# A change to a kernel

A Trainium2 kernel in raw Bass. Each change is traced through the code before it is run; then its result is given, and at the end why.

## The inputs

From the reference program:

~~~python
D_MODEL = 1024
BATCH = 1
SEQ = 512
DEPTH = 1
DEC_BATCH = 8
DEC_SEQ = 1
PAST_LEN = 2048
PAGE_SIZE = 128
N_HEADS = 8
HEAD_DIM = 128
N_KV_HEADS = 2
Q_GROUP = N_HEADS // N_KV_HEADS
ATTN_WIDTH = N_HEADS * HEAD_DIM
IDX_HEADS = 16
IDX_DIM = 64
TOPK_MAX = 256
Q_BLOCK = 128
D_INNER = 2 * D_MODEL
SSM_HEAD_DIM = 64
SSM_HEADS = D_INNER // SSM_HEAD_DIM
SSM_GROUPS = 8
HEADS_PER_GROUP = SSM_HEADS // SSM_GROUPS
D_STATE = 128
CONV_W = 4
CONV_DIM = D_INNER + 2 * SSM_GROUPS * D_STATE
CHUNK = 128
D_FF = -(-(-(-8 * D_MODEL // 3)) // 256) * 256
EPS = 1e-6
SPLIT_SIZES = (ATTN_WIDTH, N_KV_HEADS * HEAD_DIM, N_KV_HEADS * HEAD_DIM,
               IDX_HEADS * IDX_DIM, IDX_DIM, IDX_HEADS,
               D_INNER, CONV_DIM, SSM_HEADS, D_MODEL, D_MODEL)
D_IN_PROJ = (ATTN_WIDTH + 2 * N_KV_HEADS * HEAD_DIM + IDX_HEADS * IDX_DIM + IDX_DIM + IDX_HEADS
             + D_INNER + CONV_DIM + SSM_HEADS + 2 * D_MODEL)
F32 = jnp.float32
~~~

The reference program's inputs, by name, type and shape:

~~~text
x_prompt: float32 [1, 512, 1024]
x_sample: float32 [8, 1, 1024]
cache_k: float32 [1, 160, 128, 2, 128]
cache_v: float32 [1, 160, 128, 2, 128]
cache_idx_k: float32 [1, 160, 128, 64]
state_ssm: float32 [1, 8, 32, 64, 128]
state_conv: float32 [1, 8, 3, 4096]
page_table: int32 [8, 16]
norm1_w: float32 [1, 1024]
w_in: float32 [1, 1024, 10864]
idx_ln_w: float32 [1, 64]
idx_ln_b: float32 [1, 64]
conv_w: float32 [1, 4, 4096]
conv_b: float32 [1, 4096]
dt_bias: float32 [1, 32]
a_log: float32 [1, 32]
d_skip: float32 [1, 32]
ssm_norm_w: float32 [1, 2048]
w_attn_br: float32 [1, 1024, 1024]
w_ssm_br: float32 [1, 2048, 1024]
w_out: float32 [1, 1024, 1024]
norm2_w: float32 [1, 1024]
w_ffn_gate: float32 [1, 1024, 2816]
w_ffn_up: float32 [1, 1024, 2816]
w_ffn_down: float32 [1, 2816, 1024]
normf_w: float32 [1024]
~~~

## The kernel

This version passes the check below. Parts that the changes do not touch are left out, as marked.

~~~python
from contextlib import ExitStack
import concourse.bass as bass
from concourse import mybir
from concourse.alu_op_type import AluOpType as ALU
ACT = mybir.ActivationFunctionType
AX = mybir.AxisListType
# ... lines 7 to 12 stand in the diff
NB = 8
T = SEQ + NB
TH = T // 2
KT = D // P
# ... lines 17 to 19 left out
PAST = 2048
PAGE = 128
NPG = PAST // PAGE
NG = 8
NS = 128
# ... lines 25 to 27 left out
TOPK = 256
TOPK_P = 128
EPS = 1e-6
LOW = -3.0e38
MASK = -1.0e30
OPEN = 1
# ... lines 34 to 41 left out
NK = 1043
# ... lines 43 to 50 left out
def build(nc, x_prompt, x_sample, cache_k, cache_v, cache_idx_k, state_ssm, state_conv, page_table,
# ... lines 52 to 56 left out
    with ExitStack() as ctx:
        def sb(name, shape, dt=F32):
            return ctx.enter_context(nc.sbuf_tensor(name, shape, dt))
        sems = {}
        def S(name):
            if name not in sems:
                sems[name] = ctx.enter_context(nc.semaphore(name))
            return sems[name]
# ... lines 65 to 67 left out
        work = sb("work", [P, 16384])
        ssm_o = sb("ssm_o", [P, 16, T])
        ring = sb("ring", [P, NSLOT, KT, 2 * P])
        cst = sb("cst", [P, NK])
# ... lines 72 to 79 left out
        ps = ctx.enter_context(nc.psum_tensor("ps", [P, 8, 512], F32))
        ident, ones = cst[:, K_ID:K_ID + P], cst[:, K_ONE:K_ONE + P]
        blk64, tri, cbias = cst[:, K_BLK:K_BLK + P], cst[:, K_TRI:K_TRI + P], cst[:, K_CB:K_CB + P]
# ... lines 83 to 105 left out
        smp, k1 = W(keep, PAST + 1)
        sel_idx, k1 = W(k1, TOPK)
        small, k1 = W(k1, T)
        dtT = small[0:32, :]
        acT, k1 = W(k1, T)
# ... lines 111 to 132 left out
        drelu, at = W(at, 16)
# ... lines 134 to 137 left out
        dsc, at = W(at, NB * 2 * 8)
# ... lines 139 to 164 left out
        PB = [(4, 0), (4, 128), (4, 256), (5, 0), (5, 128), (5, 256), (6, 0), (6, 128), (6, 256), (6, 384)]
        amx = sb("amx", [P, 4])
        anm = sb("anm", [P, 4])
        asum = sb("asum", [P, 4])
        rt = sb("rt", [P, 5])
# ... lines 170 to 176 stand in the diff
        def R(off, *shape):
# ... lines 178 to 188 left out
        st, sa = W(sa, 2, NB, NS)
        Y, sa = W(sa, 2, T)
        th, sa = W(sa, 2, T)
        thz, sa = W(sa, 2, T)
        sqg, sa = W(sa, 2, T)
# ... lines 194 to 210 left out
        def G(*shape):
            nonlocal so
            n = 1
            for d in shape:
                n *= d
            v = smallg[:, so:so + n]
            so += n
            if len(shape) == 2:
                v = v.rearrange("p (a b) -> p a b", b=shape[1])
            if len(shape) == 3:
                v = v.rearrange("p (a b c) -> p a b c", b=shape[1], c=shape[2])
            return v
        cw = G(24)
        dtg, atg = G(4, 4), G(4, 4)
        sct = G(4, 24)
# ... lines 226 to 233 stand in the diff
        KV, da = W(da, 2, 16, 256)
# ... lines 235 to 240 left out
        pos, da = W(da, 16)
# ... lines 242 to 272 left out
        sq2s[0] = sq2s[1] = [sq2[:, 0, :], sq2[:, 1, :]]
# ... lines 274 to 279 stand in the diff
        GM_SLOTS = [0, 1, 2, 5]
# ... lines 281 to 295 left out
        SUMS_MIX, SUMS_XN, SUMS_HID = 0, 16, 32
# ... lines 297 to 303 stand in the diff
        POS_READ, LROW_READY, DEXP_DONE, PTD_READY = 1, 2, 3, 4
# ... lines 305 to 345 left out
        def load(sp, slot, src, freed=None, col=0):
# ... lines 347 to 386 left out
        def root_norm(act, e, n):
            act.wait_ge(S("norm_summed"), e + 1)
            for rows, cols in ((P, slice(0, 4)), (NB, slice(4, 5))):
                act.activation(rt[0:rows, cols], ps[0:rows, 6, cols], ACT.Sqrt, scale=1.0 / n,
                               bias=eps[0:rows, 0:1]).then_inc(S("norm_root"), 1)
# ... lines 392 to 414 left out
        def rms_dve(v, i, e, w_col):
            recip_norm(v, e)
            v.wait_ge(S("norm_copied"), 2 * e + 2)
            for k in range(KT):
                v.scalar_tensor_tensor(xn[:, k, :], xT[:, k, :], vec[:, w_col + k:w_col + k + 1], rbcs[i],
# ... lines 420 to 426 stand in the diff
            sp.sem_inc(S("sout_out"), OPEN)
            sp.dma_start(cst[:, 0:2 * P], consts[:, 0:2 * P]).then_inc(S("ident_in"), 16)
# ... lines 429 to 435 stand in the diff
                r += n
            sp.dma_start(tapload, conv_w[0].rearrange("i (n p) -> (i n) p", p=P)).then_inc(S("vecs_in"), 16)
            with nc.allow_non_contiguous_dma(reason="a few small vectors"):
                for i, v in enumerate((dt_bias, a_log)):
                    sp.dma_start(hvec[0:32, i:i + 1], v[0].rearrange("(p o) -> p o", o=1)).then_inc(S("vecs_in"), 16)
                for i, v in enumerate((idx_ln_w, idx_ln_b)):
                    for h in range(2):
                        sp.dma_start(ilv[64 * h:64 * h + 64, i:i + 1],
                                     v[0].rearrange("(p o) -> p o", o=1)).then_inc(S("vecs_in"), 16)
                sp.dma_start(dskload[0:2, 0:16], d_skip[0].rearrange("(j k) -> k j", k=2)).then_inc(S("vecs_in"), 16)
# ... lines 446 to 455 left out
                load(sp, 3 + s, w_block(w_in, (3 + s) * 256), N_QKV + 2 * s + 2)
# ... lines 457 to 467 stand in the diff
            sp.wait_ge(S("kvtok_copied"), 5)
# ... lines 469 to 493 left out
            def store_state(g):
                sp.wait_ge(S("state_new"), 2 * g + 2)
                for j in range(2):
                    sp.dma_start(ssm_sample[0].rearrange("b (j h) p n -> (h p) j b n", h=2)[
                        :, bass.ds(2 * g + j, 1)].rearrange("p o b n -> p (o b) n"), st[:, j]).then_inc(S("state_out"), 16)
            def store_conv(g):
                sp.wait_ge(S("ctok_ready"), g + 1)
                for o, c, n in ((0, 256 * g, 256), (256, DI + P * g, P), (384, DI + NG * P + P * g, P)):
                    sp.dma_start(conv_prompt[0, 0][:, bass.ds(c, n)], ctok[0:3, o:o + n]).then_inc(S("ctok_out"), 16)
                    sp.dma_start(conv_sample[0, :, 2, :][:, bass.ds(c, n)], ctok[3:11, o:o + n]).then_inc(S("ctok_out"), 16)
            def store_prompt_state(g):
                sp.wait_ge(S("sout_ready"), g + 1)
                sp.dma_start(ssm_prompt[0, 0].rearrange("h p n -> (h p) n").rearrange("(j q) n -> q j n", q=P)[
                    :, bass.ds(2 * g, 2)], sout).then_inc(S("sout_out"), 16)
            for _ in group_weights(0):
# ... lines 509 to 516 stand in the diff
            load_conv(0)
# ... lines 518 to 520 left out
            def group_io(g, more, last=False):
# ... lines 522 to 529 left out
                if not last:
                    sp.wait_ge(S("state_out"), 32 * g + 32)
# ... lines 532 to 544 left out
            def load_sbr(it, freed):
                load(sp, SBR_SLOTS[it][0], w_block(w_ssm_br, it * 256), freed[0])
                load(sp, SBR_SLOTS[it][1], w_block(w_ssm_br, it * 256, k0=D), freed[1])
# ... lines 548 to 553 stand in the diff
            sp.wait_ge(S("h_done"), 4 * NG)
# ... lines 555 to 560 stand in the diff
            for it in range(4):
# ... lines 562 to 578 left out
            for p in range(1, 4):
                for i, slot in enumerate(DOWN_SLOTS[p % 2]):
                    load_after(sp, Q_DOWN - 1 if p == 1 else Q_DOWN + p - 2, slot,
                               w_block(w_ffn_down, 256 * p, k0=D * i, kt=(8, 8, 6)[i]))
            for b in range(4):
                sp.wait_ge(S("y_ready"), 2 * b + 2)
# ... lines 585 to 591 stand in the diff
            sp.wait_ge(S("sout_out"), 16 * NG + OPEN)
        @block.tensor
        def _(pe):
# ... lines 595 to 609 left out
            def decode_scores(pe):
# ... lines 611 to 646 left out
            pe.sem_inc(S("idx_done"), TILE)
            for name in ("dec_done", "p_turned", "o_done", "logits_done"):
                pe.sem_inc(S(name), OPEN)
            pe.wait_ge(S("ident_in"), 16)
            for b in range(4):
# ... lines 652 to 654 left out
                for k in range(KT):
                    mm = pe.transpose(ps[:, 2 * (b % 2) + k // 4, (k % 4) * P:(k % 4 + 1) * P],
                                      xtok[:, b, k * P:(k + 1) * P], ident)
                mm.then_inc(S("x_turned"), 1)
            pe.wait_ge(S("xs_in"), 16)
            for k in range(KT):
                mm = pe.transpose(ps[:, 5, k * NB:(k + 1) * NB], xstok[0:NB, k * P:(k + 1) * P], ident[0:NB, 0:NB])
# ... lines 662 to 669 stand in the diff
                      stop=True).then_inc(S("tensor_mark"), 1)
# ... lines 671 to 680 left out
            pe.transpose(ps[0:NPG, 6, 0:NB], pgf[0:NB, 0:NPG], ident[0:NB, 0:NB]).then_inc(S("tensor_mark"), 1)
# ... lines 682 to 717 left out
            for b in range(5):
                n, bank = (P, 5 + b % 2) if b < 4 else (NB, 5)
# ... lines 720 to 724 left out
            def group_tile(g, i, k0=0, k1=KT):
                s, j = i // 2, i % 2
                if k0:
                    pass
                elif i == 2:
                    pe.wait_ge(S("bc_in"), 32 * g + 32)
                elif j == 0:
                    pe.wait_ge(w_in_slot[s], 16 * (g + F_SSM[s]) + 16)
                dense(pe, 6 * g + N_SSM + i, j, block_of(s, j), xns, k0=k0, k1=k1)
# ... lines 734 to 741 left out
            def values(i, kv):
                for b in range(4):
                    pe.wait_ge(S("p_ready"), 4 * i + b + 1)
                    for c in range(b + 1):
                        n = AT[b] // P + c
                        bank, col = PB[n]
# ... lines 748 to 777 left out
            def step_aux(g, prev):
# ... lines 779 to 782 left out
                for i in range(4):
                    mm = pe.transpose(ps[0:11, 5, i * P:(i + 1) * P], raw[:, i, SEQ:SEQ + 11], ident)
                mm.then_inc(S("ctok_done"), 1)
                for i in range(4):
                    mm = pe.transpose(ps[:, 4, i * 24:(i + 1) * 24], scl[:, i * P:(i + 1) * P], ident[0:24, 0:24])
                if prev:
# ... lines 789 to 794 stand in the diff
            def step_turn(g, prev):
                pe.wait_ge(S("ctok_ready"), g + 1)
                pe.wait_ge(S("silu_done"), 4 * g + 3)
                for c in range(4):
                    pe.transpose(ps[:, 5, c * P:(c + 1) * P], xc[:, 2, c * P:(c + 1) * P], ident)
# ... lines 800 to 823 left out
            def step_y(g, c):
# ... lines 825 to 835 left out
                                  start=False, stop=True)
# ... lines 837 to 847 stand in the diff
                if prev:
                    spread_norm(pe, g)
                step_turn(g, prev)
                D(2)
                step_decode(g)
# ... lines 853 to 860 stand in the diff
                    D(5, 5, 8)
                step_y(g, 2)
                step_y(g, 3)
                if not more:
# ... lines 865 to 871 stand in the diff
                group(g, True, True)
            group(NG - 1, True, False)
# ... lines 874 to 879 stand in the diff
            def sbr(it, j):
# ... lines 881 to 883 left out
                dense(pe, SBR_TILES[it] + j, j, block_of(slots[0], j) + block_of(slots[1], j),
# ... lines 885 to 895 stand in the diff
            pe.wait_ge(S("norm_copied"), 2 * NG + 2)
            pe.wait_ge(S("decode_read"), POS_READ)
            pe.wait_ge(S("vector_mark"), QK_NEW_READY)
            pe.matmul(ps[0:64, 7, TOPK:TOPK + 1], qk_new.rearrange("p b h -> p (b h)"), ones[:, 0:1],
# ... lines 900 to 985 left out
            def head(q, sums=None):
# ... lines 987 to 1045 left out
        def _(act):
# ... lines 1047 to 1130 left out
            for b in range(5):
                n, bank = (P, 5 + b % 2) if b < 4 else (NB, 5)
                act.wait_ge(S("kv_turned"), b + 1)
                act.activation(kvtok[0:n, b, :], ps[0:n, bank, :], ACT.Copy).then_inc(S("kvtok_copied"), 1)
            with act.Fori(0, NH // 2) as k:
                for i in (2 * k, 2 * k + 1):
                    for b in range(4):
                        act.wait_ge(S("neg_max"), 4 * i + b + 1)
                        l = lg[:, AT[b]:AT[b] + EXT[b]]
                        act.activation(l, l, ACT.Exp, scale=SCALE, bias=anm[:, b:b + 1],
                                       accum_out=asum[:, b:b + 1]).then_inc(S("exp_done"), 1)
# ... lines 1142 to 1150 left out
            def tile_in(g, i):
# ... lines 1152 to 1158 left out
                else:
                    j = i - 4
                    z = ssm_o[:, bass.ds(2 * g + j, 1), :].rearrange("p o (h t) -> p (o h) t", h=2)
                    act.activation(two(thz[:, j, :]), tile_out(j), ACT.Tanh, scale=0.5).then_inc(S("thz_ready"), 1)
                    act.activation(z, tile_out(j), ACT.Copy, scale=0.5).then_inc(S("dense_read"), 1)
            def gate_ahead(i):
                if i < 2:
                    act.wait_ge(S("ctok_done"), NG)
# ... lines 1167 to 1176 stand in the diff
                    act.wait_ge(S("y_done"), 4 * g)
                abc = decays[c % 2]
                for r in range(4):
                    act.activation(M2[:, c % 2, r * P:(r + 1) * P], abc[:, r * P:(r + 1) * P], ACT.Relu, scale=-1.0,
                                   bias=atg[:, c, r:r + 1]).then_inc(S("E_relu"), 1)
                act.activation(Cx2[:, c % 2, :], abc, ACT.Exp).then_inc(S("abc_read"), 1)
                act.wait_ge(S("E_relu"), 16 * g + 4 * c + 4)
                act.activation(M2[:, c % 2, :], M2[:, c % 2, :], ACT.Exp, scale=-1.0).then_inc(S("E_ready"), 1)
                if c < 2 or more:
                    act.wait_ge(S("abc_read"), 4 * g + c + 1)
# ... lines 1187 to 1191 left out
            def group(g, prev, more):
                for i in range(4):
                    act.wait_ge(S("cw_ready"), 3 * g + 3)
                    act.activation(xc[:, i, 0:SEQ], raw[:, i, 0:SEQ], ACT.Identity, scale=cw[:, 5 * i:5 * i + 1],
                                   bias=cw[:, 5 * i + 4:5 * i + 5]).then_inc(S("tap0"), 1)
# ... lines 1197 to 1255 left out
            act.wait_ge(S("sout_out"), 16 * NG - 16 + OPEN)
            act.activation(sout, ps[:, 4, P:3 * P].rearrange("p (j n) -> p j n", n=P), ACT.Copy).then_inc(S("sout_ready"), 1)
            def gate_tile(n, j, free):
# ... lines 1259 to 1261 left out
                act.activation(two(gate[:, j, :]), tile_out(j), ACT.Tanh, scale=0.5).then_inc(S("dense_read"), 1)
            def sbr(it, j):
                act.wait_ge(S("dense_done"), SBR_TILES[it] + 1 + j)
                if it:
# ... lines 1266 to 1276 stand in the diff
            for b in range(NB):
# ... lines 1278 to 1282 left out
            act.wait_ge(S("tensor_mark"), LK_TURNED)
            act.activation(lrow[0:64, :], ps[0:64, 7, 0:TOPK + 1], ACT.Copy).then_inc(S("decode_read"), 1)
            act.wait_ge(S("vector_mark"), DMAX_READY)
            act.activation(lrow[0:64, :], lrow[0:64, :], ACT.Exp, scale=SCALE, bias=dmax,
                           accum_out=dsum).then_inc(S("decode_read"), 1)
# ... lines 1288 to 1325 left out
            for i in range(11):
# ... lines 1327 to 1334 left out
                for j in range(2):
# ... lines 1336 to 1338 left out
                    act.activation(gate[:, j, :], h[j], ACT.Tanh, scale=0.5).then_inc(S("gate_read"), 1)
# ... lines 1340 to 1348 left out
                    act.activation(dst[:, h * 512:(h + 1) * 512], ps[0:n, 2 * (b % 2) + h, :], ACT.Copy).then_inc(S("y_ready"), 1)
# ... lines 1350 to 1356 stand in the diff
            for b in range(5):
                v.wait_ge(S("norm_squared"), b + 1)
                dst, src = (sqsum[:, b * P:(b + 1) * P], sqx[b % 2]) if b < 4 else (sqsum[:, SEQ:T], sqxs)
                v.tensor_reduce(dst, src.rearrange("p k t -> p t k"), AX.X, ALU.add).then_inc(S("squares_added"), 1)
# ... lines 1361 to 1365 left out
            chain = Chain(v, S("dt_steps"))
# ... lines 1367 to 1434 left out
            for b in (1, 2, 3):
                d = sc[:, X0[b] + b * P:X0[b] + (b + 1) * P]
                v.scalar_tensor_tensor(d, cbias, -LOW / -MASK, d, ALU.mult, ALU.add).then_inc(S("sc_ready"), 1)
            v.wait_ge(S("sc_ready"), 3)
# ... lines 1439 to 1445 stand in the diff
                    v.wait_ge(S("dec_done"), OPEN + 2 * k + o + 1)
                    v.wait_ge(S("dsc_ready"), OPEN + 2 * k + o)
                    v.scalar_tensor_tensor(drs.rearrange("p (a h) -> p a h", h=IH),
                                           ps[:, 6 + o, 0:P].rearrange("p (a h) -> p a h", h=IH), 0.0,
                                           wbc[:, bass.ds(k, 1), :].broadcast_to((P, 8, IH)),
                                           ALU.max, ALU.mult).then_inc(S("drs_done"), 1)
                    v.wait_ge(S("drs_done"), OPEN + 2 * k + o + 1)
                    v.tensor_reduce(dsc[:, bass.ds(16 * k + 8 * o, 8)], drs.rearrange("p (a h) -> p a h", h=IH),
                                    AX.X, ALU.add).then_inc(S("dsc_ready"), 1)
            def prompt_round(r):
                for b in (1, 2, 3):
                    v.wait_ge(S("top_cut"), OPEN + 3 * r)
                    v.sem_inc(S("pad"), 1)
# ... lines 1459 to 1461 left out
                    v.sem_inc(S("pad"), 1)
# ... lines 1463 to 1475 left out
            with v.Fori(0, NH) as i:
                for b in range(4):
                    if b == 0:
                        v.wait_ge(S("p_turned"), OPEN + 4 * i)
                    v.wait_ge(S("logits_done"), OPEN + 4 * i + b + 1)
                    v.sem_inc(S("pad"), 1)
                    mask = cbias if b == 0 else sc[:, X0[b]:X0[b] + EXT[b]]
                    v.tensor_tensor_reduce(lg[:, AT[b]:AT[b] + EXT[b]], ps[:, b, 0:EXT[b]], mask, 1.0, LOW,
                                           ALU.add, ALU.max, amx[:, b:b + 1]).then_inc(S("logits_read"), 1)
                    v.wait_ge(S("logits_read"), OPEN + 4 * i + b + 1)
# ... lines 1486 to 1492 left out
            v.wait_ge(S("o_done"), OPEN + NH)
# ... lines 1494 to 1516 stand in the diff
                    v.wait_ge(S("dense_read"), 6 * g + N_SSM + 5 + j)
                    z = ssm_o[:, bass.ds(2 * g + j, 1), :].rearrange("p o t -> p (o t)")
# ... lines 1519 to 1525 left out
            def group(g, prev, more):
                if prev:
                    v.wait_ge(S("abc_read"), 4 * g)
                    v.wait_ge(S("Y_ready"), 2 * g)
# ... lines 1530 to 1535 stand in the diff
                        for i in (2 * pair, 2 * pair + 1):
                            v.wait_ge(S("tap%d" % (t - 1)), 4 * g + i + 1)
                            v.scalar_tensor_tensor(xc[:, i, 0:SEQ], raw[:, i, t:t + SEQ], cw[:, 5 * i + t:5 * i + t + 1],
                                                   xc[:, i, 0:SEQ], ALU.mult,
# ... lines 1540 to 1552 stand in the diff
                for c in range(2):
                    v.tensor_tensor(xdt[:, 2 * c:2 * c + 2, :].rearrange("p c (r q) -> p c r q", q=64),
                                    ps[:, 6 + c, :].rearrange("p (c r q) -> p c r q", r=4, q=64),
                                    dtg[:, 2 * c:2 * c + 2, :].unsqueeze(3).broadcast_to((P, 2, 4, 64)),
                                    ALU.mult).then_inc(S("xdt_ready"), 1)
                v.wait_ge(S("wexp_ready"), g + 1)
                v.wait_ge(S("xdt_ready"), 2 * g + 2)
# ... lines 1560 to 1566 stand in the diff
                v.wait_ge(S("bcast_done"), 2 * g + 1)
                for j in range(2):
# ... lines 1569 to 1575 left out
                    v.tensor_tensor(st[:, j], st[:, j], t2, ALU.add).then_inc(S("state_new"), 1)
                v.wait_ge(S("bcast_done"), 2 * g + 2)
                for j in range(2):
# ... lines 1579 to 1581 left out
                    v.tensor_tensor(t2, ps[:, 4:6, :].rearrange("p k (b n) -> p (k b) n", n=NS), st[:, j],
                                    ALU.mult).then_inc(S("C_used"), 1)
                    v.wait_ge(S("C_used"), 2 * g + j + 1)
                    v.tensor_reduce(ys[:, j, :], t2, AX.X, ALU.add).then_inc(S("ys_ready"), 1)
# ... lines 1586 to 1592 stand in the diff
                    v.wait_ge(S("y_done"), 4 * g + c + 1)
# ... lines 1594 to 1596 left out
                    else:
                        v.tensor_tensor(hT.rearrange("p (r q) -> p r q", q=64), hT.rearrange("p (r q) -> p r q", q=64),
                                        ealast_all[:, bass.ds(4 * g, 4), c:c + 1].broadcast_to((P, 4, 64)),
# ... lines 1600 to 1609 stand in the diff
                    v.wait_ge(S("ys_ready"), 2 * g + j + 1)
                    v.scalar_tensor_tensor(Y[:, j, SEQ:T], xc[:, j, SEQ:T], cw[:, 20 + j:21 + j], ys[:, j, :],
                                           ALU.mult, ALU.add).then_inc(S("Y_sum"), 1)
                for j in range(2):
                    v.wait_ge(S("Y_sum"), 4 * g + 2 * j + 2)
                    v.wait_ge(S("z_ready"), 2 * g + j + 1)
# ... lines 1616 to 1621 stand in the diff
                group(g, True, True)
# ... lines 1623 to 1625 left out
            def gated(it, *js):
                for j in js or (0, 1):
                    v.wait_ge(S("dense_read"), SBR_TILES[it] + 1 + j)
                    m = mix[:, 2 * it + j, :]
# ... lines 1630 to 1636 stand in the diff
                                   ALU.subtract).then_inc(S("dpg_ready"), 1)
            v.wait_ge(S("aux_done"), NG + 1)
            v.tensor_tensor(qk_new.rearrange("p b (g h) -> p g h b", g=2),
                            qkvs[:, 0:8, :].rearrange("p (g h) b -> p g h b", g=2),
                            qkvs[:, 8:10, :].unsqueeze(2).broadcast_to((P, 2, 4, NB)), ALU.mult).then_inc(S("vector_mark"), 1)
            gated(0)
            v.wait_ge(S("decode_read"), POS_READ)
            v.wait_ge(S("dpg_ready"), 2)
            chain(v.tensor_scalar(posc, pos, float(PAST - 1), None, ALU.min))
            v.tensor_scalar(gone, pos, PAST - 0.5, MASK, ALU.is_gt, ALU.mult).then_inc(S("dpg_ready"), 1)
# ... lines 1647 to 1753 left out
            def hidden(i):
# ... lines 1755 to 1757 left out
                for j in range(2):
                    v.wait_ge(S("combined"), 5 * q + MADE_C12 + j)
                    ins = v.scalar_tensor_tensor(hid[:, 2 * i + j, :], hid[:, 2 * i + j, :], 0.5, stages[j], ALU.mult, ALU.mult)
# ... lines 1761 to 1918 left out
~~~

## The check

Each version is built for the chip and then run in the instruction-level simulator with its race detector on. The run must end, and the outputs must be finite and agree with the reference within bounds. A version can fail by a data race, a semaphore race, a deadlock, NaN or inf, wrong values, a read of memory that it has not written, or a refusal by the build. The simulator fills memory that was never written with NaN and refuses most reads of bytes that still belong to an earlier tile.

## Change 1, to the kernel above

~~~diff
--- before.py
+++ after.py
@@ -7,6 +7,7 @@
 F32 = mybir.dt.float32
 I32 = mybir.dt.int32
 U32 = mybir.dt.uint32
+BF16 = mybir.dt.bfloat16
 P = 128
 D = 1024
 SEQ = 512
@@ -170,7 +171,17 @@
         idxT = sb("idxT", [P, 24], I32)
         gidx = sb("gidx", [P, 16], U32)
         m8 = sb("m8", [P, 3, 8])
-        scratch = nc.dram_tensor("decode_scores", (NB, PAST), F32, kind="Internal").ap()
+        rank_rows = nc.dram_tensor("key_ranks", (NB, PAST), BF16, kind="Internal").ap()
+        sel = sel_idx
+        score = sel[:, 0:136].rearrange("p (b k) -> p b k", k=17)
+        cand, counts, enough = [sel[:, 136 + 24 * i:160 + 24 * i].rearrange("p (j b) -> p j b", b=NB) for i in range(3)]
+        digit, step, found, keep_n, sign = [sel[:, 208 + 8 * i:216 + 8 * i] for i in range(5)]
+        found_i, step_i, cand_i = found.bitcast(I32), step.bitcast(I32), cand.bitcast(I32)
+        above = small[:, 0:204].bitcast(BF16).rearrange("p (j b k) -> p j b k", b=NB, k=17)
+        above_1 = above[:, 0]
+        codes = sb("codes", [P, 16, 3], I32)
+        units_of = sb("units_of", [P, 16])
+        other = sb("other", [P, 2])
         iqslot = [ikt3, ikt1]
         decay_rows = nc.dram_tensor("decay_rows", (4, 32, P), F32, kind="Internal").ap()
         ring_flat = ring[:].rearrange("p s k c -> p (s k c)")[:, 3 * SLOT:]
@@ -226,8 +237,6 @@
         sc0, sc1, sc2, sc3 = G(4, NB), G(4, NB), G(4, NB), G(4, NB)
         xdts, ys = G(2, NB), G(2, NB)
         wexp = G(4, 4)
-        dm8 = G(8)
-        dix = sb("dix", [NB, 8], U32)
         pgb32 = sb("pgb32", [P, P], I32)
         mix, da = W(0, KT, T)
         hid, _ = W(0, FT, T)
@@ -274,6 +283,14 @@
         sqsums = [sqsum, sqsum, gate[:, 0, :]]
         rbcs = [rbc, rbc, gate[:, 1, :]]
         raw_flat = raw.rearrange("p i t -> p (i t)")
+        over, tied, rank = [raw_flat[:, 136 * i:136 * i + 136].rearrange("p (b k) -> p b k", k=17) for i in range(3)]
+        own, first_key, last_new = raw_flat[:, 408:440], raw_flat[:, 440:472], raw_flat[:, 472:480]
+        over_t, tied_t = raw_flat[:, 480:608], raw_flat[:, 608:736]
+        restart, slot_c = raw_flat[:, 736:864], raw_flat[:, 864:866]
+        need, row = raw_flat[:, 866:874], raw_flat[:, 874:938].bitcast(BF16)
+        hits = raw_flat[:, 938:954]
+        ranks = [smp[:, 0:D].bitcast(BF16)] + [st[:, 0].rearrange("p b n -> p (b n)").bitcast(BF16)]
+        marks = th.rearrange("p j t -> p (j t)")[:, 0:D].bitcast(BF16)
         gates_ahead = [raw_flat[:, 2 * T:3 * T], raw_flat[:, 3 * T:4 * T], thz[:, 0, :], thz[:, 1, :],
                        gate[:, 0, :], gate[:, 1, :]]
         SBR_SLOTS = [(0, 1), (3, 4), (0, 1), (3, 4)]
@@ -297,7 +314,7 @@
         DONE_6, DONE_7, DONE_2, DONE_5, DONE_3, DONE_4 = 1, 2, 3, 4, 5, 6
         MADE_U2, MADE_U4, MADE_C22, MADE_C12, MADE_C21 = 1, 2, 3, 4, 5
         VECS_TURNED, IK_MEAN, PAGES_TURNED, IK_VAR, PAGES_SPREAD, TOK_TURNED = 1, 2, 3, 4, 5, 6
-        WBC_DONE, IK_TURNED, POS_TURNED, LK_TURNED, DP_TURNED, DVALUES_DONE = 7, 8, 9, 10, 11, 12
+        WBC_DONE, IK_TURNED, LK_TURNED, DP_TURNED, DVALUES_DONE = 7, 8, 9, 10, 11
         EPS_SET, IQ_ZERO, PAGES_F, DT_ABS, IK_SQ_IN, PAGEST, HEADS_MASKED = 1, 2, 3, 4, 5, 6, 7
         GIDX_READY, IK_READY, IDX_ZERO, WK_READY, MASK_READY, RAW_ZERO = 8, 9, 10, 11, 12, 13
         QK_NEW_READY, ROWS_READY, LK_READY, DMAX_READY, DP_READY, DO_READY = 14, 15, 16, 17, 18, 19
@@ -420,7 +437,7 @@
                                        ALU.mult, ALU.mult).then_inc(S("norm_ready"), 1)
         def load_decays(eng, g, c):
             eng.dma_start(decays[c % 2], decay_rows[c:c + 1, bass.ds(4 * g, 4), :].rearrange("o r l -> (o r l)")
-                          .partition_broadcast(P)).then_inc(S("decays_in%d" % (c % 2)), 16)
+                          .partition_broadcast(P)).then_inc(S("spread_in%d" % (c % 2)), 16)
         block = ctx.enter_context(nc.Block())
         @block.sync
         def _(sp):
@@ -429,7 +446,7 @@
             for b in range(4):
                 sp.dma_start(xtok[:, b, :], x_prompt[0, b * P:(b + 1) * P, :]).then_inc(S("x%d_in" % b), 16)
             sp.dma_start(xstok[0:NB, :], x_sample[:, 0, :]).then_inc(S("xs_in"), 16)
-            sp.dma_start(cst[:, 2 * P:NK], consts[:, 2 * P:NK]).then_inc(S("consts_in"), 16)
+            sp.dma_start(cst[:, 2 * P:NK], consts[:, 2 * P:NK]).then_inc(S("vecs_in"), 16)
             r = 0
             for v, n in ((norm1_w[0], 8), (norm2_w[0], 8), (normf_w, 8), (ssm_norm_w[0], 16), (conv_b[0], 32)):
                 sp.dma_start(vload[r:r + n, :], v.rearrange("(n p) -> n p", p=P)).then_inc(S("vecs_in"), 16)
@@ -457,11 +474,9 @@
             sp.wait_ge(S("ik_steps"), 2)
             sp.dma_start(iqsw[0:64].rearrange("p j b -> p (j b)"), iqs[64:P].rearrange("p j b -> p (j b)")).then_inc(S("iqs_swapped"), 16)
             sp.dma_start(iqsw[64:P].rearrange("p j b -> p (j b)"), iqs[0:64].rearrange("p j b -> p (j b)")).then_inc(S("iqs_swapped"), 16)
-            sp.wait_ge(S("dsc_ready"), OPEN + 16)
-            sp.dma_start(scratch.rearrange("b (o p k) -> p (b o) k", o=2, k=8),
-                         dsc.rearrange("p (a k) -> p a k", k=8)).then_inc(S("dsc_out"), 16)
-            sp.wait_ge(S("dsc_out"), 16)
-            sp.dma_start(smp[0:NB, 0:PAST], scratch).then_inc(S("smp_in"), 16)
+            sp.wait_ge(S("new_score"), 1)
+            with nc.allow_non_contiguous_dma(reason="eight scores"):
+                sp.dma_start(score[0:1, :, 16:17].rearrange("o b k -> o (b k)"), digit[0:NB, 0:1]).then_inc(S("new_score_in"), 16)
             sp.wait_ge(S("iktok_copied"), 2)
             sp.dma_start(ik_prompt[0, 0].rearrange("(b p) d -> p b d", p=P), iktok[:, 0:4, :]).then_inc(S("stored"), 16)
             sp.dma_start(ik_sample[0, :, 0], iktok[0:NB, 4, :]).then_inc(S("stored"), 16)
@@ -509,8 +524,8 @@
                 pass
             sp.wait_ge(S("tensor_mark"), TOK_TURNED)
             sp.dma_start(decay_rows.rearrange("c h l -> h c l"),
-                         acT[0:32, 0:SEQ].rearrange("h (c l) -> h c l", l=P)).then_inc(S("decays_out"), 16)
-            sp.wait_ge(S("decays_out"), 16)
+                         acT[0:32, 0:SEQ].rearrange("h (c l) -> h c l", l=P)).then_inc(S("rows_out"), 16)
+            sp.wait_ge(S("rows_out"), 16)
             for c in range(2):
                 load_decays(sp, 0, c)
             sp.wait_ge(S("o_done"), OPEN + NH)
@@ -548,6 +563,15 @@
             sp.dma_start(pgb32[:], page_table.rearrange("b n -> (b n)").partition_broadcast(P)).then_inc(S("pgb_in"), 16)
             group_io(NG - 1, False, last=True)
             load_sbr(0, (N_SBR + 2, N_SBR + 4))
+            sp.wait_ge(S("state_out"), 32 * NG)
+            sp.wait_ge(S("rank_ready"), 1)
+            sp.dma_start(rank_rows.rearrange("b (o p k) -> p (b o) k", o=2, k=8),
+                         row.rearrange("p (a k) -> p a k", k=8)).then_inc(S("rows_out"), 16)
+            sp.wait_ge(S("rows_out"), 32)
+            def load_ranks(b):
+                sp.dma_start(ranks[b % 2], rank_rows[b].partition_broadcast(P)).then_inc(S("spread_in%d" % (b % 2)), 16)
+            for b in range(2):
+                load_ranks(b)
             store_prompt_state(NG - 1)
             sp.wait_ge(S("sout_out"), 16 * NG + OPEN)
             sp.wait_ge(S("y_done"), 4 * NG)
@@ -555,6 +579,9 @@
             sp.wait_ge(S("ys_ready"), 2 * NG)
             load_sbr(1, (None, None))
             load(sp, GM_SLOTS[3], w_block(w_in, C_GM + 768))
+            for b in range(2, NB):
+                sp.wait_ge(S("ranked"), 2 * (b - 2) + 2)
+                load_ranks(b)
             load_sbr(2, (N_SBR + 8, None))
             load_sbr(3, (N_SBR + 10, None))
             freed = ((N_SBR + 14, None), (None, None), (N_SBR + 16, None), (N_ATT + 2, N_ATT + 4))
@@ -585,7 +612,6 @@
                 sp.dma_start(y_prompt[0, b * P:(b + 1) * P, :], ytok[:, b, :]).then_inc(S("stored"), 16)
             sp.wait_ge(S("y_ready"), 10)
             sp.dma_start(y_sample[:, 0, :], ystok[0:NB, :]).then_inc(S("stored"), 16)
-            sp.wait_ge(S("smp_in"), 16)
             sp.wait_ge(S("stored"), 12 * 16)
             sp.wait_ge(S("ctok_out"), 96 * NG)
             sp.wait_ge(S("state_out"), 32 * NG)
@@ -662,8 +688,7 @@
             mm.then_inc(S("x_turned"), 1)
             pe.wait_ge(S("squares_added"), 5)
             sum_squares(pe, 0, sqsum)
-            pe.wait_ge(S("consts_in"), 16)
-            pe.wait_ge(S("vecs_in"), 16 * 13)
+            pe.wait_ge(S("vecs_in"), 16 * 14)
             pe.transpose(ps[:, 4, 0:72], vload[0:72, :], ident[0:72, 0:72])
             pe.transpose(ps[:, 4, 128:256], tapload, ident)
             pe.matmul(ps[:, 4, 256:272], cst[0:2, K_HALF:K_HALF + P], dskload[0:2, :], start=True,
@@ -789,6 +814,10 @@
                     for j in range(2):
                         mm = pe.transpose(ps[:, 4, P + j * P:P + (j + 1) * P], hT[:, j * P:(j + 1) * P], ident)
                 mm.then_inc(S("aux_done"), 1)
+            def count(i, bank, n):
+                pe.wait_ge(S("counts_ready"), i + 1)
+                pe.matmul(ps[:, bank, 0:n], ones, counts.rearrange("p j b -> p (j b)")[:, 0:n], start=True,
+                          stop=True).then_inc(S("counted"), 1)
             def step_norm(g):
                 pe.wait_ge(S("sqg_added"), g + 1)
                 sum_squares(pe, g + 1, sqg[:, 0, :])
@@ -837,11 +866,17 @@
                 pe.wait_ge(S("xw_ready"), g + 1)
                 pe.matmul(ps[:, 5, 256 * (c % 2):256 * (c % 2) + 256], Bt[:, c, :], xw[:, c, :],
                           start=True, stop=True).then_inc(S("y_done"), 1)
+            def rank_sums():
+                pe.wait_ge(S("counts_ready"), 2 * NG + 2)
+                pe.matmul(ps[:, 4, 0:32], tri, own, start=True, stop=True)
+                pe.matmul(ps[:, 4, 32:64], ones, own, start=True, stop=True)
+                pe.matmul(ps[:, 4, 64:72], ones, last_new, start=True, stop=True).then_inc(S("counted"), 1)
             def group(g, prev, more):
                 D = (lambda *a: group_tile(g + 1, *a)) if more else last_tile
                 D(0, 0, 4)
                 step_aux(g, prev)
                 D(0, 4, 8)
+                count(2 * g + 1, 7, 24)
                 if prev:
                     step_norm(g - 1)
                 D(1)
@@ -853,8 +888,11 @@
                 D(3)
                 step_cb(g)
                 D(4)
+                count(2 * g + 2, 4, 24)
                 step_y(g, 0)
                 D(5, 0, 4)
+                if not more:
+                    rank_sums()
                 step_y(g, 1)
                 D(5, 4, 5)
                 if more:
@@ -865,7 +903,9 @@
                     D(5, 5, 8)
             pe.wait_ge(S("o_read"), OPEN + NH)
             pe.wait_ge(S("vector_mark"), RAW_ZERO)
-            for i in range(2, 6):
+            group_tile(0, 2)
+            count(0, 7, 8)
+            for i in range(3, 6):
                 group_tile(0, i)
             group(0, False, True)
             with pe.Fori(1, NG - 1) as g:
@@ -874,6 +914,7 @@
             step_norm(NG - 1)
             spread_norm(pe, NG)
             pe.wait_ge(S("h_done"), 4 * NG)
+            pe.wait_ge(S("rank_ready"), 1)
             for j in range(2):
                 mm = pe.transpose(ps[:, 4, P + j * P:P + (j + 1) * P], hT[:, j * P:(j + 1) * P], ident)
             mm.then_inc(S("aux_done"), 1)
@@ -885,11 +926,7 @@
                       [ssm_o[:, k, :] for k in range(16)], ready=("ssm_ready", 0) if it + j == 0 else None)
             sbr(0, 0)
             sbr(0, 1)
-            pe.wait_ge(S("dtop_kept"), 4 * NG + OPEN)
             pe.wait_ge(S("sout_ready"), NG)
-            for o in range(2):
-                mm = pe.transpose(ps[:, 4, NB * o:NB * o + NB], sel_idx[0:NB, o * P:(o + 1) * P], ident[0:NB, 0:NB])
-            mm.then_inc(S("tensor_mark"), 1)
             sbr(1, 0)
             sbr(1, 1)
             sbr(2, 0)
@@ -1167,10 +1204,12 @@
                     act.wait_ge(S("dconv_done"), NG)
                 else:
                     act.wait_ge(S("z_ready"), 2 * NG)
+                if i == 4:
+                    act.wait_ge(S("counts_ready"), 2 * NG + 1)
                 act.wait_ge(S("dense_done"), N_SBR + i + 1)
                 act.activation(two(gates_ahead[i]), tile_out(i % 2), ACT.Tanh, scale=0.5).then_inc(S("dense_read"), 1)
             def chunk(g, c, more):
-                act.wait_ge(S("decays_in%d" % (c % 2)), 32 * g + 16 * (c // 2) + 16)
+                act.wait_ge(S("spread_in%d" % (c % 2)), 32 * g + 16 * (c // 2) + 16)
                 if c > 1:
                     act.wait_ge(S("y_done"), 4 * g + c - 1)
                 elif not isinstance(g, int) or g > 0:
@@ -1266,11 +1305,16 @@
                     act.wait_ge(S("mixed"), 2 * it)
                 act.activation(two(mix[:, 2 * it + j, :]), tile_out(j), ACT.Copy, scale=0.5).then_inc(S("dense_read"), 1)
             act.wait_ge(S("ssm_ready"), 2 * NG)
-            act.wait_ge(S("dtop_kept"), 4 * NG + OPEN)
+            def positions(b):
+                act.wait_ge(S("spread_in%d" % (b % 2)), 32 * NG + 16 * (b // 2) + 16)
+                for o in range(2):
+                    act.activation(marks, ranks[b % 2], ACT.Sign, scale=-1.0, bias=slot_c[:, o:o + 1],
+                                   accum_out=hits[:, NB * o + b:NB * o + b + 1]).then_inc(S("ranked"), 1)
+            for b in range(NB):
+                positions(b)
+            act.wait_ge(S("decode_read"), POS_READ)
             sbr(0, 0)
             sbr(0, 1)
-            act.wait_ge(S("tensor_mark"), POS_TURNED)
-            act.activation(pos, ps[:, 4, 0:16], ACT.Copy).then_inc(S("decode_read"), 1)
             sbr(1, 0)
             sbr(1, 1)
             sbr(2, 0)
@@ -1350,7 +1394,7 @@
         @block.vector
         def _(v):
             v.sem_inc(S("idx_added"), HEAD)
-            for name in ("drs_done", "dsc_ready", "top_cut", "logits_read", "dtop_cut", "dtop_kept"):
+            for name in ("drs_done", "dsc_ready", "top_cut", "logits_read"):
                 v.sem_inc(S(name), OPEN)
             v.memset(eps[:], EPS).then_inc(S("vector_mark"), 1)
             v.memset(IQ, 0.0).then_inc(S("vector_mark"), 1)
@@ -1439,7 +1483,13 @@
             v.tensor_copy(wk, sc).then_inc(S("vector_mark"), 1)
             v.wait_ge(S("wbc_ready"), 2)
             chain(v.tensor_tensor(drelu[0:NB, :], drelu[0:NB, :], tok[0:NB, 4, 32:48], ALU.mult))
-            chain(v.tensor_reduce(smp[0:NB, PAST:PAST + 1], drelu[0:NB, :], AX.X, ALU.add))
+            v.memset(score[:, :, 16:17], LOW)
+            v.tensor_reduce(digit[0:NB, 0:1], drelu[0:NB, :], AX.X, ALU.add).then_inc(S("new_score"), 1)
+            for s in range(16):
+                v.memset(units_of[:, s:s + 1], 2.0 ** (30 - 2 * s))
+            chain(v.tensor_scalar(other[:, 0:1], ident[:, 0:1], -LOW, LOW, ALU.mult, ALU.add))
+            for j in range(3):
+                v.tensor_scalar(codes[:, :, j], units_of[:], j + 1.0, 2139095040.0, ALU.mult, ALU.min)
             v.wait_ge(S("vector_mark"), WK_READY)
             def decode_sums(k):
                 for o in range(2):
@@ -1494,23 +1544,77 @@
             v.memset(raw[:, :, 0:3], 0.0).then_inc(S("vector_mark"), 1)
             v.wait_ge(S("vector_mark"), RAW_ZERO)
             v.wait_ge(S("cwg_ready"), 12)
-            def top(g, *pieces):
-                best, row = dm8[0:NB, :], smp[0:NB, :]
-                for piece in pieces:
-                    r = piece // 3
-                    if piece % 3 == 0:
-                        v.wait_ge(S("dtop_cut"), 4 * g + r + OPEN)
-                        v.sem_inc(S("pad"), 1)
-                        v.max(best, row).then_inc(S("dtop_max"), 1)
-                    elif piece % 3 == 1:
-                        v.wait_ge(S("dtop_max"), 4 * g + r + 1)
-                        v.wait_ge(S("dtop_kept"), 4 * g + r + OPEN)
-                        v.sem_inc(S("pad"), 1)
-                        v.max_index(dix[:], best, row).then_inc(S("dtop_index"), 1)
-                    else:
-                        v.match_replace(row, best, row, -3.3e38).then_inc(S("dtop_cut"), 1)
-                        v.wait_ge(S("dtop_index"), 4 * g + r + 1)
-                        v.tensor_copy(sel_idx[0:NB, bass.ds(32 * g + 8 * r, 8)], dix[:]).then_inc(S("dtop_kept"), 1)
+            def chosen(ins, g, n):
+                ins.then_inc(S("digits"), 1)
+                v.wait_ge(S("digits"), 12 * g + n)
+            def sign_search():
+                v.wait_ge(S("new_score_in"), 16)
+                v.wait_ge(S("dsc_ready"), OPEN + 16)
+                chain(v.tensor_copy(score[:, :, 0:16], dsc.rearrange("p (b k) -> p b k", k=16)))
+                chain(v.tensor_scalar(above_1, score, 0.0, None, ALU.is_ge))
+                v.tensor_reduce(counts[:, 0], above_1, AX.X, ALU.add).then_inc(S("counts_ready"), 1)
+            def sign_found():
+                v.wait_ge(S("counted"), 1)
+                chain(v.tensor_scalar(enough[:, 0], ps[:, 7, 0:NB], float(TOPK), None, ALU.is_ge))
+                v.tensor_scalar(sign, enough[:, 0], 2.0, -1.0, ALU.mult, ALU.add)
+                chain(v.tensor_scalar(keep_n, enough[:, 0], float(TOPK - (PAST + 2 - TOPK)), float(PAST + 2 - TOPK), ALU.mult, ALU.add))
+                turn_scores()
+                chain(v.memset(found, 0.0))
+            def turn_scores():
+                chain(v.tensor_tensor(score, score, sign.unsqueeze(2).broadcast_to((P, NB, 17)), ALU.mult))
+                chain(v.tensor_scalar(score[:, :, 16], score[:, :, 16], ident[:, 0:1], other[:, 0:1], ALU.mult, ALU.add))
+            def search(g, h):
+                n = 6 * h
+                chosen(v.tensor_tensor(cand_i, found_i.unsqueeze(1).broadcast_to((P, 3, NB)),
+                                       codes[:, bass.ds(2 * g + h, 1), :].rearrange("p o j -> p (o j)").unsqueeze(2).broadcast_to((P, 3, NB)),
+                                       ALU.bitwise_or), g, n + 1)
+                for j in range(3):
+                    ins = v.tensor_tensor(above[:, j], score, cand[:, j].unsqueeze(2).broadcast_to((P, NB, 17)), ALU.is_ge)
+                chosen(ins, g, n + 2)
+                v.tensor_reduce(counts, above, AX.X, ALU.add).then_inc(S("counts_ready"), 1)
+            def search_found(g, h, bank):
+                n = 6 * h
+                v.wait_ge(S("counted"), 2 * g + h + 2)
+                chosen(v.tensor_tensor(enough, ps[:, bank, 0:24].rearrange("p (j b) -> p j b", b=NB),
+                                       keep_n.unsqueeze(1).broadcast_to((P, 3, NB)), ALU.is_ge), g, n + 3)
+                chosen(v.tensor_reduce(digit, enough.rearrange("p j b -> p b j"), AX.X, ALU.add), g, n + 4)
+                chosen(v.tensor_scalar(step_i, digit, units_of[:, bass.ds(2 * g + h, 1)], None, ALU.mult), g, n + 5)
+                chosen(v.tensor_tensor(found_i, found_i, step_i, ALU.bitwise_or), g, n + 6)
+            def rank_keys():
+                turn_scores()
+                chain(v.tensor_tensor(found, found, sign, ALU.mult))
+                limit = found.unsqueeze(2).broadcast_to((P, NB, 17))
+                v.tensor_tensor(over, score, limit, ALU.is_gt)
+                chain(v.tensor_tensor(tied, score, limit, ALU.is_equal))
+                for i, t in enumerate((over, tied)):
+                    v.tensor_reduce(own[:, 16 * i:16 * i + 16].rearrange("p (b o) -> p b o", o=2),
+                                    t[:, :, 0:16].rearrange("p b (o k) -> p b o k", o=2), AX.X, ALU.add)
+                v.tensor_copy(last_new, over[:, :, 16]).then_inc(S("counts_ready"), 1)
+                chain(v.tensor_reduce(slot_c[:, 0:1], tri, AX.X, ALU.add))
+                v.tensor_scalar(slot_c[:, 1:2], slot_c[:, 0:1], -1.0, P + P + 0.5, ALU.mult, ALU.add)
+                chain(v.tensor_scalar(slot_c[:, 0:1], slot_c[:, 0:1], -1.0, P + 0.5, ALU.mult, ALU.add))
+                r3 = restart.rearrange("p (a k) -> p a k", k=8)
+                chain(v.memset(restart, 1.0))
+                chain(v.memset(r3[:, :, 0:1], 0.0))
+            def rank_found():
+                v.wait_ge(S("counted"), 2 * NG + 2)
+                chain(v.tensor_tensor(first_key, ps[:, 4, 0:32], own, ALU.subtract))
+                odd = first_key.rearrange("p (t b o) -> p t b o", t=2, o=2)[:, :, :, 1]
+                total = ps[:, 4, 32:64].rearrange("p (t b o) -> p t b o", t=2, o=2)
+                chain(v.tensor_tensor(odd, odd, total[:, :, :, 0], ALU.add))
+                chain(v.tensor_reduce(need, total[:, 0], AX.X, ALU.add))
+                chain(v.tensor_tensor(need, need, ps[:, 4, 64:72], ALU.add))
+                chain(v.tensor_scalar(need, need, -1.0, float(TOPK), ALU.mult, ALU.add))
+                for i, (t, c) in enumerate(((over, over_t), (tied, tied_t))):
+                    keys = t[:, :, 0:16].rearrange("p b (o k) -> p b o k", o=2)
+                    head = keys[:, :, :, 0]
+                    chain(v.tensor_tensor(head, head, first_key[:, 16 * i:16 * i + 16].rearrange("p (b o) -> p b o", o=2), ALU.add))
+                    chain(v.tensor_copy(rank[:, :, 0:16], t[:, :, 0:16]))
+                    chain(v.tensor_copy(c.rearrange("p (b k) -> p b k", k=16), rank[:, :, 0:16]))
+                    chain(v.tensor_tensor_scan(c, restart, c, 0.0, ALU.mult, ALU.add))
+                chain(v.tensor_tensor(tied_t.rearrange("p (b k) -> p b k", k=16), tied_t.rearrange("p (b k) -> p b k", k=16),
+                                      need.unsqueeze(2).broadcast_to((P, NB, 16)), ALU.min))
+                v.tensor_tensor(row, tied_t, over_t, ALU.add).then_inc(S("rank_ready"), 1)
             def z_gate(g):
                 for j in range(2):
                     v.wait_ge(S("thz_ready"), 2 * g + j + 1)
@@ -1530,6 +1634,7 @@
                 v.tensor_copy(cw, cwg[:, bass.ds(g, 1), :].rearrange("p o t -> p (o t)")).then_inc(S("cw_ready"), 1)
                 v.tensor_copy(dtg, tok[:, 0:4, bass.ds(4 * g, 4)]).then_inc(S("cw_ready"), 1)
                 v.tensor_copy(atg, actok[:, :, bass.ds(4 * g, 4)]).then_inc(S("cw_ready"), 1)
+                search(g, 0)
                 v.wait_ge(S("cw_ready"), 3 * g + 3)
                 for pair in range(2):
                     for t in range(1, 4):
@@ -1540,13 +1645,13 @@
                                                    ALU.add).then_inc(S("tap%d" % t if t < 3 else "conv_done"), 1)
                 v.tensor_tensor(wexp, alast_all[:, bass.ds(4 * g, 4), :].rearrange("p r c -> p c r"), atg,
                                 ALU.subtract).then_inc(S("wdiff"), 1)
+                search_found(g, 0, 7)
                 if prev:
                     recip_norm(v, g)
                 for i in range(4):
                     v.wait_ge(S("th_ready"), 4 * g + i + 1)
                     v.scalar_tensor_tensor(xc[:, i, :], th[:, i % 2, :], 1.0, xc[:, i, :], ALU.add,
                                            ALU.mult).then_inc(S("silu_done"), 1)
-                top(g, 0)
                 if prev:
                     norm(g - 1)
                 v.wait_ge(S("turned"), g + 1)
@@ -1560,7 +1665,6 @@
                 v.tensor_tensor(xw.rearrange("p c (r q) -> p (c r) q", q=64), xdt.rearrange("p c (r q) -> p (c r) q", q=64),
                                 wexp.rearrange("p c r -> p (c r)").unsqueeze(2).broadcast_to((P, 16, 64)),
                                 ALU.mult).then_inc(S("xw_ready"), 1)
-                top(g, 1, 2)
                 v.wait_ge(S("silu_done"), 4 * g + 4)
                 v.tensor_tensor(xdts, xc[:, 0:2, SEQ:T], dts_all[:, bass.ds(2 * g, 2), :], ALU.mult).then_inc(S("xdts_ready"), 1)
                 v.wait_ge(S("xdts_ready"), g + 1)
@@ -1586,7 +1690,10 @@
                 v.wait_ge(S("cb_done"), g + 1)
                 v.tensor_tensor(CBm, ps[:, 5, :].rearrange("p (c l) -> p c l", l=P),
                                 tri.unsqueeze(1).broadcast_to((P, 4, P)), ALU.mult).then_inc(S("CBm_ready"), 1)
-                top(g, 3, 4, 5, 6, 7, 8)
+                search(g, 1)
+                search_found(g, 1, 4)
+                if not more:
+                    rank_keys()
                 for c in range(4):
                     if c == 3 and more:
                         z_gate(g + 1)
@@ -1600,10 +1707,8 @@
                                         ALU.mult).then_inc(S("h_decayed"), 1)
                         v.wait_ge(S("h_decayed"), 3 * g + c)
                         v.tensor_tensor(hT, hT, inc, ALU.add).then_inc(S("h_done"), 1)
-                    if c == 0:
-                        top(g, 9, 10)
-                    if c == 1:
-                        top(g, 11)
+                    if c == 0 and not more:
+                        rank_found()
                 for j in range(2):
                     v.scalar_tensor_tensor(Y[:, j, 0:SEQ], xc[:, j, 0:SEQ], cw[:, 20 + j:21 + j], ps[:, 6 + j, :],
                                            ALU.mult, ALU.add).then_inc(S("Y_sum"), 1)
@@ -1616,6 +1721,8 @@
                     v.tensor_tensor(Y[:, j, :], Y[:, j, :], ssm_o[:, bass.ds(2 * g + j, 1), :].rearrange("p o t -> p (o t)"),
                                     ALU.mult).then_inc(S("Y_ready"), 1)
             v.wait_ge(S("tok_copied"), 4)
+            sign_search()
+            sign_found()
             z_gate(0)
             group(0, False, True)
             with v.Fori(1, NG - 1) as g:
@@ -1630,7 +1737,8 @@
                     gt = gates_ahead[2 * it + j] if it < 3 else gate[:, j, :]
                     v.scalar_tensor_tensor(m, gt, 1.0, m, ALU.add, ALU.mult).then_inc(S("mixed"), 1)
             v.wait_ge(S("pgb_in"), 16)
-            v.wait_ge(S("dtop_kept"), 4 * NG + OPEN)
+            v.wait_ge(S("ranked"), 2 * NB)
+            v.tensor_scalar(pos, hits, 0.5, PAST / 2.0, ALU.mult, ALU.add).then_inc(S("decode_read"), 1)
             chain(v.tensor_scalar(pgb.rearrange("p b j -> p (b j)"), pgb32[:], float(PAGE), None, ALU.mult))
             v.tensor_copy(dpg[:, :, 0:1], pgb[:, :, 0:1]).then_inc(S("dpg_ready"), 1)
             v.scalar_tensor_tensor(dpg[:, :, 1:NPG], pgb[:, :, 1:NPG], -float(PAGE), pgb[:, :, 0:NPG - 1], ALU.add,
~~~

### Trace

1. Hunks in order.
 - Names: `rank_rows` in DRAM replaces `scratch`. `score`, `cand`, `counts`, `enough` and five 8-wide vectors go in `sel_idx`; `above` in `small`; new tensors are `codes`, `units_of`, `other`; `dm8` and `dix` go.
 - Overlays: `over` … `hits` in `raw_flat[0:954]`, `ranks` in `smp` and `st[:, 0]`, `marks` in `th`.
 - Marks: POS_TURNED is removed and later numbers drop by one.
 - Semaphores: `decays_in*` becomes `spread_in*`, `consts_in` joins `vecs_in`, `decays_out` becomes `rows_out`.
 - SP: eight new scores go to `score`; rank rows are stored, then broadcast eight times.
 - PE: `count` on banks 7 and 4, `rank_sums` on bank 4, and the index transposes go.
 - ACT: a `counts_ready` wait in `gate_ahead(4)`, and `positions`.
 - Vector: a radix search replaces `top`; `rank_keys` and `rank_found` are added; `pos` comes from `hits`.

2. Sizes. `score` is 8·17 = 136, the three 24-wide blocks end at 208, and the vectors end at 248 of 256. `above` is 3·8·17 = 408 bf16 = 204 words. `hits` ends at 954, below `gates_ahead[0]` at 2T = 1040. `smp[:, 0:D]` holds 2048 bf16, and so does `st[:, 0]` (8·128 words). All fit.

3. Does the search find the 256th key? Keys number 2049. With 256 or more scores at or above 0, `keep_n` = 256; otherwise it is 1794 on negated scores, since 2049 − 256 + 1 = 1794. At s = 0 the codes are 2^30, then 2^31 and 3·2^30, both clipped to 2139095040, the bits of inf, which no score reaches. At s = 1 units are 2^28, and at s = 15 they are 1. Eight groups of two digits cover 32 bits. `other` is 0 on partition 0 and LOW elsewhere, so column 16 stays LOW there after negation. The value is right.

4. Do the Vector waits match? `digits` rises 12 per group: n = 1..6, then 7..12. `found` is cleared under `chain` first. The `units_of` memsets precede the chained `other`, so `codes` reads finished data. Closed.

5. Counting handshake. `counts_ready`: sign 1; g = 0 gives 2 and 3; g = 3 gives 8 and 9; g = 7 gives 16 and 17; `rank_keys` gives 18. `count(i)` asks for i + 1, `rank_sums` for 18. `counted` follows equally, and `search_found` waits for 2g + h + 2. Exact.

6. Bank 7 at `count(2 * g + 1, 7, 24)`: the previous group's Vector reads of `ps[:, 6 + j, :]` precede `search(g, 0)`, whose increment PE awaits. After it, `step_turn` waits for `silu_done`, and Vector issues those after `search_found(g, 0, 7)`. `recip_norm` also follows. This bank is ordered.

7. Bank 4 at `count(2 * g + 2, 4, 24)`: the `C_used` reads precede `search(g, 1)`. In the last group `rank_sums` awaits 18, after the earlier count was read, and the final `hT` transposes gained `pe.wait_ge(S("rank_ready"), 1)`. The PSUM page's has_written rule does no harm, as all three matmuls start fresh and none accumulates. Closed.

8. Rank arithmetic. `tri` gives an inclusive prefix over partitions; subtracting `own` makes it exclusive, and the odd half gets the total of the even half. `restart` is zero at each eighth entry. `row` is at most 256, exact in bf16. `slot_c` is p + 0.5 and p + 128.5. The sign sum is 2c − 2048, so `pos` = c, and 2048 triggers `gone`. Values hold.

9. Overlay lifetimes. `raw` is read by PE in `step_aux`, before count 16, and by the taps, before `conv_done`; `rank_keys` is later. `st` is overwritten after `state_out` 32·NG and `rank_ready`. `mix` is written after ACT's wait on POS_READ, which follows all `ranked` increments. No overlap is left unordered in the printed lines.

10. Does `spread_in` stay unambiguous? The decay loads give 32 per group per parity, so before the last group each semaphore is at 224. ACT waits at g = 7: c = 0 for 240 on `spread_in0`, c = 1 for 240 on `spread_in1`, c = 2 for 256 on `spread_in0`, c = 3 for 256 on `spread_in1`. `load_ranks(0)` and `load_ranks(1)` add 16 to the same two, aiming at 272.

11. What holds those rank loads back? SP waits for `state_out` 32·NG, `rank_ready` 1 and `rows_out` 32. `rank_ready` comes from `rank_found()`, which Vector runs at `c == 0`. It needs `y_done` for chunk 0 and `counted` 18, and PE issues `rank_sums` before `step_y(g, 1)`. None of these needs ACT's chunk 3.

12. Could a hidden ordering close it? D(5) may need ACT to have read tile 3, but ACT's chunk 3 also waits `y_done` 4g + 2, which PE gives only after `rank_sums`. So that read must precede chunk 3's completion and cannot require it. SP's `y_done` 4·NG wait stands after `load_ranks(b)`. The issuing lines of `load_decays` for c = 3 and part of `group_io` are left out; the printed waits do not show c = 3 consumed.

13. Consequence. With the c = 3 decay DMA in flight at 240, `load_ranks(1)` can add its 16 and meet ACT's wait for 256 before the decay row lands. The Trainium skill's DMA page warns of this: two DMAs in flight sharing one semaphore let the later one's engine completions fill the count, and completion is not FIFO. Before the change, each decay load on a parity followed the consumption of the previous one. The later rank loads are held by `ranked`, and `rows_out` is awaited at 16 before its second use, so only the handover from decays to ranks on `spread_in0/1` is open.

14. Other places. `vecs_in` is awaited at the full 14·16. ACT waits POS_READ before its own `decode_read` increments. The new-score DMA moves [8, 1] into eight strided places of one partition, equal in count. No cycle shows: `new_score` is raised before the decode sums.

15. Forecast. Values, banks and counts trace correctly; the exposed point is decays and ranks sharing `spread_in0/1` in the last group, where a different DMA can satisfy ACT's wait. That points to a semaphore race, with some doubt because lines of `group_io` and `chunk` are left out.

Verdict before the run: it fails with a semaphore race (chance of passing: 35 in 100).

### Result

The version produced NaN or inf.

~~~text
NonfiniteError: work has 17408 nonfinite elements, 100%
~~~

## Trying a fix

The message's 17408 is 128 × 8 × 17, the size of the broadcast candidate that `search` compares with `score`; the likely owner of that storage is `work`. In `codes`, units 2^30 times 2 or 3 are clipped to 2139095040, whose bits are inf. With `found` still 0, `cand_i` for j = 1 becomes those bits in every lane, so the first digit's comparison reads `cand[:, j]` as 100% inf. Step 3 saw these bits but not the refusal. The repair needs a finite ceiling above every score: 2139094912 is the fp32 integer just below, bits 0x7F7FFF80, about 3.4028e38. Separately, step 13's handover is mended: `abc_read` at 4·NG follows ACT's last decay waits and must precede the rank loads.

~~~diff
--- before.py
+++ after.py
@@ -569,4 +569,5 @@
                          row.rearrange("p (a k) -> p a k", k=8)).then_inc(S("rows_out"), 16)
             sp.wait_ge(S("rows_out"), 32)
+            sp.wait_ge(S("abc_read"), 4 * NG)
             def load_ranks(b):
                 sp.dma_start(ranks[b % 2], rank_rows[b].partition_broadcast(P)).then_inc(S("spread_in%d" % (b % 2)), 16)
@@ -1490,5 +1491,5 @@
             chain(v.tensor_scalar(other[:, 0:1], ident[:, 0:1], -LOW, LOW, ALU.mult, ALU.add))
             for j in range(3):
-                v.tensor_scalar(codes[:, :, j], units_of[:], j + 1.0, 2139095040.0, ALU.mult, ALU.min)
+                v.tensor_scalar(codes[:, :, j], units_of[:], j + 1.0, 2139094912.0, ALU.mult, ALU.min)
             v.wait_ge(S("vector_mark"), WK_READY)
             def decode_sums(k):
~~~

The clipped candidates become finite and still exceed every score, so the first digit keeps its value and later digits reach inf only for a threshold near 1.7e38. The added SP wait uses an existing semaphore; ACT's chunk 3 needs `y_done`, which waits on no rank load, so no cycle shows. The remaining risk is a second fault behind the first, in the rank overlays or in left-out lines that the run never reached. Chance of passing: 72 in 100.

The patched version failed with a data race.

~~~text
RaceCondition: Single-core race (core 0)
WRITE(work) without proper synchronization with prior op WRITE(work) which is Activation instruction #640, but this WRITE is only synchronized with Activation instructions through #638.
Prior Instruction I-5268 : ACT Activation wait:S[spread_in0]>=272 out=[dt.bfloat16@work_set+14520:[[32768, 128], [1, 2048]], dt.float32@work_set+938:[[16384, 128], [1, 1]]] in=[dt.bfloat16@work_set+24576:[[32768, 128], [1, 2048]], dt.float32@work_set+864:[[16384, 128], [1, 1]], -1, 0] func=ActivationFunctionType.Sign  update:S[ranked]++1
Current Instruction I-5269 : ACT Activation out=[dt.bfloat16@work_set+14520:[[32768, 128], [1, 2048]], dt.float32@work_set+946:[[16384, 128], [1, 1]]] in=[dt.bfloat16@work_set+24576:[[32768, 128], [1, 2048]], dt.float32@work_set+865:[[16384, 128], [1, 1]], -1, 0] func=ActivationFunctionType.Sign  update:S[ranked]++1
~~~

### A second try, on top of the first

The first fault is gone: the search ran through without inf, and this run reached a race that the first fault had hidden. In `positions`, both passes of the `for o in range(2)` loop write the whole of `marks`, at offset 14520 with 2048 bf16 elements. I-5268 is o = 0 with `hits` at 938 and scale operand `slot_c` at 864 as bias; I-5269 is o = 1, at 946 and 865. The `hits` columns differ, but the sign vectors land on the same bytes. I-5269 has no wait on Activation instruction #640, being synchronized only through #638, so two writes in one engine's program order count as unordered. The next call's first write has the same gap: its `spread_in` wait proves the DMA, not the previous Sign. The repair is a wait on `ranked` after every Sign, at 2b + o + 1; it covers both pairs without more storage.

~~~diff
--- before.py
+++ after.py
@@ -1312,4 +1312,5 @@
                     act.activation(marks, ranks[b % 2], ACT.Sign, scale=-1.0, bias=slot_c[:, o:o + 1],
                                    accum_out=hits[:, NB * o + b:NB * o + b + 1]).then_inc(S("ranked"), 1)
+                    act.wait_ge(S("ranked"), 2 * b + o + 1)
             for b in range(NB):
                 positions(b)
~~~

Each Sign raises `ranked` once, in order, so the wait names exactly the write just issued and the last one asks for 16, the full 2·NB. ACT waits only on its own finished instruction, so no cycle can form, and SP's and Vector's `ranked` waits keep their counts. The remaining risk lies after this point: the reuse of `work` by later stages, and values that no run has yet compared with the reference. Chance of passing: 77 in 100.

The patched version passed the check.

The pass confirms finite codes and ordered Signs. The `abc_read` wait was in both patched runs and is untested alone; "must precede the rank loads" rests partly on the left-out issue of the last decay loads. "scale operand `slot_c` at 864 as bias" is wrong: `slot_c` is the bias, the scale -1.0. The second patch cures the reported race by making each Sign wait for the one before it. It was not run on a chip.

## Why change 1 failed

The deciding rule comes from the check: NaN or inf fails a version, and the first run shows that inf in an on-chip tensor is enough once an instruction reads it as fp32, even if it need not reach an output. Before the change no candidates were built from integer bits, so no such operand arose. Any finite limit above the scores leaves the counts unchanged, because a real score is below inf and below the limit alike, and column 16 off partition 0 stays at LOW. By that arithmetic only the checker objects; no chip run was made.

The second rule is the race detector's: on the Activation engine, program order does not by itself order two writes of the same bytes, and the later must come after a wait that covers the earlier one's completion or after an explicit drain. Before the change this loop of Signs and its shared `marks` did not exist. Nothing reads `marks` as data, and the sums go to separate columns of `hits`, so the printed lines show no wrong value from this race; the wait supplies the order that the detector asks for.

The trace in hindsight. Step 3 held the answer: codes "clipped to 2139095040, the bits of inf, which no score reaches". It checked only the result of the comparison and closed with "The value is right", although the check lists NaN or inf as a failure and `cand` is read as fp32. Step 15 repeated this with "Values, banks and counts trace correctly" and so forecast a semaphore race. Holding the s = 0 candidates against that rule would have shown a failure certain on every schedule, before the last group.

Steps 10 to 13 named a different hazard: rank loads sharing `spread_in0/1` with the last decays. Their numbers (224, 240, 256, 272) recount correctly. The patched version closes it with `sp.wait_ge(S("abc_read"), 4 * NG)`, which holds the rank loads until ACT has read the last decay row. No run reached the last group without that wait, so whether the checker would have reported it stays open.

Step 9 was too wide in saying that no overlap is left unordered. It compared tiles with each other and missed that successive `act.activation(marks, ...)` calls overlap themselves. The second run reported exactly that.

To carry over. When integer bit patterns are built and then read as fp32, evaluate the extreme and clipped patterns as floats, and hold them against a check that can reject inf in intermediate data as well as in outputs. Check a throwaway output too: the detector asks for an order between repeated Activation writes to it, even if nothing reads it.
